# A change to a kernel

A Trainium2 kernel in raw Bass for eight cores. Each change is traced through the code before it is run; then its result is given, and at the end why.

## The inputs

From the reference program:

~~~python
D_MODEL = 1024
BATCH = 4
SEQ = 4096
DEPTH = 1
HEAD_DIM = 64
HEADS_PER_GROUP = D_MODEL // 128
ATT_GROUPS = ((128, 1), (512, 4), (2048, 16))
N_ATT_GROUPS = len(ATT_GROUPS)
N_ATT_HEADS = N_ATT_GROUPS * HEADS_PER_GROUP
ATT_WIDTH = N_ATT_HEADS * HEAD_DIM
ATT_OUT_WIDTH = HEADS_PER_GROUP * HEAD_DIM
ROT_DIM = HEAD_DIM // 4
ROPE_THETA = 500000.0
Q_BLOCK = 128
POOL_WINDOWS = (2, 4, 8, 16)
POOL_GROUPS = len(POOL_WINDOWS)
POOL_GROUP_WIDTH = D_MODEL // 8
POOL_WIDTH = POOL_GROUPS * POOL_GROUP_WIDTH
IN_WIDTH = 3 * ATT_WIDTH + POOL_WIDTH + 2 * D_MODEL
D_FF = -(-8 * D_MODEL // (3 * 256)) * 256
NORM_EPS = 1e-6
kernel_name = "hybrid_dilated_attn_pool_gated_block"
def setup_inputs(seed: int = 0) -> dict:
    key = jax.random.key(seed)
    ks = jax.random.split(key, 16)
    f32 = jnp.float32
    def dense(k, shape, fan_in):
        return jax.random.normal(k, shape, f32) * (fan_in ** -0.5)
    def gain(k, shape):
        return jnp.ones(shape, f32) + 0.02 * jax.random.normal(k, shape, f32)
    return {
        "x": jax.random.normal(ks[0], (BATCH, SEQ, D_MODEL), f32),
        "norm_mix": gain(ks[1], (DEPTH, D_MODEL)),
        "w_in": dense(ks[2], (DEPTH, D_MODEL, IN_WIDTH), D_MODEL),
        "w_pool_group": dense(ks[3], (DEPTH, POOL_GROUPS, POOL_GROUP_WIDTH, POOL_GROUP_WIDTH), POOL_GROUP_WIDTH),
        "pool_scale": gain(ks[4], (DEPTH, POOL_WIDTH)),
        "w_att_branch": dense(ks[5], (DEPTH, ATT_OUT_WIDTH, D_MODEL), ATT_OUT_WIDTH),
        "w_pool_branch": dense(ks[6], (DEPTH, POOL_WIDTH, D_MODEL), POOL_WIDTH),
        "w_out": dense(ks[7], (DEPTH, D_MODEL, D_MODEL), D_MODEL),
        "norm_ffn": gain(ks[8], (DEPTH, D_MODEL)),
        "w_ffn_gate": dense(ks[9], (DEPTH, D_MODEL, D_FF), D_MODEL),
        "w_ffn_up": dense(ks[10], (DEPTH, D_MODEL, D_FF), D_MODEL),
        "w_ffn_down": dense(ks[11], (DEPTH, D_FF, D_MODEL), D_FF),
        "norm_final": gain(ks[12], (D_MODEL,)),
    }
~~~

## The kernel

This version passes the check below. Parts that the changes do not touch are left out, as marked.

~~~python
import numpy as np
import concourse.bass as bass
import concourse.mybir as mybir
from concourse.bass_utils import run_bass_kernel_spmd
from contextlib import ExitStack
from dataclasses import dataclass, field
F32 = mybir.dt.float32
BF16 = mybir.dt.bfloat16
ALU = mybir.AluOpType
AF = mybir.ActivationFunctionType
D = 1024
S = 4096
NT = 2048
DFF = 2816
NJ = 22
EPS = 1e-6
GROUPS = ((128, 1), (512, 4), (2048, 16))
NBLK = (17, 20, 32)
BASE = 16512
UT_H, UT_O, ATT = 0, 8192, 16384
CST, MSK, ONE = 20480, 20608, 21120
A0 = 21248
QK_OFF = (A0, A0 + 3744, A0 + 7968)
V_OFF = (A0 + 2112, A0 + 6048, A0 + 11040)
ACC = A0 + 14112
WP = A0 + 18208
PT = A0 + 21280
RP, RPS, RT1, RT2 = A0 + 22816, A0 + 23584, A0 + 24352, A0 + 24736
TABO = A0 + 25120
NTMP = A0 + 28864
WP2 = A0 + 29888
POOLT = (WP2, A0 + 2048, A0 + 1024, A0)
MERGED, HT4, HT5 = A0 + 3744, A0 + 11936, A0 + 18208
SIG, M12, RING = ACC, ACC + 2048, (TABO, TABO + 2208)
WO = (A0 + 3072, A0 + 24352, A0 + 26656, A0 + 28864, A0 + 29376, A0 + 30912, A0 + 31424, MSK)
ACTT, RS2 = 8192, 19456
FT, SQ2 = ACC, A0
WGU = (TABO, A0 + 3744, A0 + 5792)
WD = (A0 + 7840, A0 + 28192)
SIL = A0 + 10656
OST = (A0 + 27168, A0 + 27680, A0 + 2048, A0 + 2560)
LQK = (4224, 4608, 6144)
TOFF = (0, 2112, 4416)
PIECES = ((2048, 512), (2560, 512), (3072, 512), (3584, 512), (1536, 512), (1024, 512), (512, 512), (0, 512))
LAG, TURN = 15, 5
ADDS = dict(
    one=dict(one=1), vones=dict(vones=1),
    sqa=dict(sq_a=1), sqd=dict(sq_d=1), norm=dict(filled=1, root=2, u=8),
    qk=dict(filled=1, out_a=1), va=dict(filled=1, out_a=1), vd=dict(filled=1, out_d=1),
    gather=dict(rin=32, rps=80), turn=dict(rt=3), back=dict(rout=16, rope=32),
    scores=dict(scored=1, exp=1, masked=1), wsum=dict(summed=1), acc=dict(acc=1), div=dict(den=3, att=2),
    zhalo=dict(filled=1, out_a=4), z=dict(filled=1, out_a=1), zedge=dict(zedge=1), poolmm=dict(filled=1, out_a=1),
    pool=dict(pool=0), gate=dict(filled=1), tanh=dict(out_a=1), yp=dict(filled=1, out_d=1),
    light=dict(branched=1, gm=2), branches=dict(branched=2, gm=3),
    ht=dict(htin=64), zw=dict(zw=16),
    out=dict(outd=1, ht=1), sumsq=dict(sq2a=1), addsq=dict(sq2d=1), mean=dict(stat=1), root2=dict(root2=2),
    ft=dict(ft=1), gu=dict(fg=1, fu=1, sil=1, actt=1), down=dict(downd=1, ht=1), sq7=dict(sq7=1),
    mean2=dict(stat=1), fin=dict(fin=1), hg=dict(hg=1), hgmul=dict(hgm=1))
EMPTIED = dict(norm=("root", 1), qk=("out_a", 0), va=("out_a", 0), vd=("out_d", 0), scores=("exp", 0), acc=("acc", 0),
               zhalo=("out_a", 0), z=("out_a", 0), poolmm=("out_a", 0), tanh=("out_a", 0), yp=("out_d", 0),
               light=("gm", 1), yA=("gm", 2), yP=("gm", 1), out=("ht", 0), root2=("root2", 1), down=("ht", 0),
               sil=("sil", 0), actt=("actt", 0))
# ... lines 63 to 78 left out
class Plan:
    def __init__(self):
        self.order, self.count = [], dict.fromkeys((s for a in ADDS.values() for s in a), 0)
# ... lines 82 to 85 left out
        self.n_item, self.since, self.need, self.even = 0, 0, 1, None
# ... lines 87 to 101 left out
    def put(self, kind, banks=(), **kw):
        it = Item(kind, banks=tuple(banks), **kw)
        it.held = tuple(self.stood[b] for b in it.banks if self.stood[b] is not None)
        for sem, k in ADDS.get(kind, {}).items():
            self.count[sem] += k
        it.at = {**self.count, **self.marks}
        for b in it.banks:
            self.stood[b] = (kind, it)
        self.order.append(it)
        return it
    def emptied_by(self, it, kind, by):
        for b in it.banks:
            if self.stood[b] is not None and self.stood[b][1] is it:
                self.stood[b] = (kind, by)
    def take(self):
        b = 8 - self.nbanks + self.nbank % self.nbanks if self.nbanks > 2 else 4 + self.nbank % 2
        self.nbank += 1
        return (b,)
    def tile(self, u, typ, m, part="own", src=None):
        return lambda: self.put("qk", self.take(), u=u, c=typ, m=m, part=part, src=self.source(src))
    def vtile(self, u, blocks, src=None, on_act=False):
        def emit():
            on_dve = u < 2 and not on_act
            it = self.put("vd" if on_dve else "va", self.take(), u=u, ref=blocks, src=self.source(src))
            self.marks["v_d" if on_dve else "v_a", u] = self.count["out_d" if on_dve else "out_a"]
            return it
        return emit
    def side_by_side(self, items):
        for item in items:
            self.run(item)
        items = self.order[-len(items):]
        for it in items:
            it.side = items
    def source(self, src):
        return self.normed[src] if isinstance(src, int) else src
    def halo(self, u, m=0, src=None):
        return self.tile(u, 1, m, "halo", src)
    def unit_items(self, u):
        items = [self.tile(u, typ, m) for typ in range(2) for m in range(4)]
        items += [self.halo(u, m) for m in range(4 if u % 3 == 2 else 1)]
        blocks = v_blocks(u % 3)
        return items + [self.vtile(u, blocks[b:b + 4]) for b in range(0, len(blocks), 4)], len(items)
    def pair_mode(self, on):
        self.nbanks, self.nbank = 2 if on else 4, 0
    def finish_due(self):
        if self.due and self.norm_q:
            self.put_div()
        self.due = False
    def put_div(self):
        sp, c = self.norm_q.pop(0)
        self.put("div", u=sp, c=c)
    def scores(self, u, s, k=0):
        it = self.put("scores", (0, 1) if k == 0 else (6, 7), u=u, m=s, k=k, c=self.nstep % 3)
        self.nstep += 1
        self.pend.append(it)
    def weighted(self):
        sc = self.pend.pop(0)
        s = sc.m
        self.put("wsum", () if s % 2 else (2, 3), u=sc.u, m=s, ref=sc)
        if s % 2:
            acc = self.put("acc", u=sc.u, m=s // 2)
            self.stood[2] = self.stood[3] = ("acc", acc)
            if sc.u % 3 == 2 and s == 7:
                self.norm_q += [(sc.u // 3, c) for c in range(4)]
    def do_step(self):
        self.finish_due()
        if self.nbanks == 2:
            while self.pend:
                self.weighted()
            for k in range(2):
                self.scores(*self.steps.pop(0), k)
            self.since, self.need = 0, 3
        else:
            if len(self.pend) > 1:
                self.weighted()
            u, s = self.steps.pop(0)
            self.scores(u, s)
            self.since, self.need = 0, 1 + s % 2 if self.even is None else self.even
        self.due = True
    def turn(self):
        _, u, j = self.turns.pop(0)
        self.put("turn", u=u, m=j)
        if j == 3:
            self.put("back", u=u)
    def finish_turns(self):
        while self.turns:
            self.turn()
    def run(self, item, u_done=None):
        it = item()
        self.n_item += 1
        if u_done is not None:
            self.to_gather.append(u_done)
        if self.to_gather and not self.turns:
            v = self.to_gather.pop(0)
            self.put("gather", u=v)
            self.turns += [(self.n_item + TURN + (j if v else 0), v, j) for j in range(4)]
            self.ready[v] = self.n_item + (LAG if v else 14)
        while self.turns and self.turns[0][0] <= self.n_item:
            self.turn()
        self.since += 1
        if self.since == 2:
            self.finish_due()
        if self.since >= self.need and self.steps:
            r = self.ready[self.steps[0][0]]
            if r is not None and r <= self.n_item:
                if self.steps[0] == (0, 0):
                    self.pair_mode(True)
                self.do_step()
        return it
    def retire(self, u):
        while self.steps and self.steps[0][0] <= u:
            self.do_step()
        while self.pend and self.pend[0].u <= u:
            self.weighted()
    def squares(self, i, c0=0, c1=8, half=-1):
        out = []
        for c in range(c0, c1):
            on_dve = c % 2 if half >= 0 else False
            out.append(self.put("sqd" if on_dve else "sqa", m=i, c=c, k=half))
        return out
    def norm(self, i, sq, half=-1):
        self.normed[i] = self.put("norm", self.take(), m=i, k=half, ref=sq, after=self.normed[i - 2] if i > 1 else None)
        if i == 5:
            self.marks["u5"] = self.count["u"]
        return self.normed[i]
    def front(self):
# ... lines 228 to 238 left out
        def half_items(h, src):
            return [self.tile(0, typ, h, "half", src) for typ in range(2)] + [self.vtile(0, b0[2 * h:2 * h + 2], src)]
        def of(u, m):
            return [self.tile(u, 0, m, src=m), self.tile(u, 1, m, src=m),
                    self.vtile(u, b0[4 * m:4 * m + 4] if u == 0 else b1[m:16:4], m, u == 0)]
        def squares(i):
            sq[i] = self.squares(i)
        def norm(i):
            self.norm(i, sq[i])
            if i < 4:
                for k in range(2):
                    self.put("x", m=i + 3, k=k)
# ... lines 251 to 281 left out
        self.put("tab", u=1)
        self.run(a[2])
        self.run(a[5])
        norm(4)
        squares(5)
        self.side_by_side(b[0:2] + b[3:5])
        self.run(self.halo(0, 0, 4), 0)
        for k in range(2):
            self.put("x", m=7, k=k)
        self.run(b[2])
        self.run(b[5])
        norm(5)
        self.run(self.vtile(0, b0[16:17], 4, True))
        squares(6)
        self.run(self.halo(1, 0, 4), 1)
        self.run(self.vtile(1, b1[16:20], 4, True))
        self.pair_mode(False)
        far = [self.tile(2, typ, m) for typ in range(2) for m in range(4)]
        far += [self.halo(2, m, 7 - m) for m in (3, 2)]
        far += [self.vtile(2, b2[k:k + 4]) for k in range(0, 16, 4)]
        far += [self.halo(2, m, 7 - m) for m in (1, 0)]
# ... lines 303 to 322 left out
            if u + 3 < 12:
                self.put("wp", u=u + 3)
            if u == 9:
                for gz in range(3):
                    self.put("zw", c=gz)
            if u == 10:
                self.put("zw", c=3)
                self.put("wpg")
    def pooled(self, z):
        while any(p.m == z.m for p in self.b1_pend):
            self.pool_mm()
        k = z.c + 2 + (2 if z.m == 0 else 0)
        self.count["pool"] += k
        p = self.put("pool", c=z.c, m=z.m, n=k, ref=z, after=self.pre_at.get(z.m))
        self.b1_pend.append(p)
        self.pooled_at[z.c, z.m] = p
    def pool_mm(self):
        p = self.b1_pend.pop(0)
        self.pre_at[p.m] = self.put("poolmm", self.take(), c=p.c, m=p.m, ref=p)
        self.marks["poolt"] = self.count["out_a"]
    def z_item(self, gz, tg):
        def emit():
            if len(self.b1_pend) > 2:
                self.pool_mm()
            it = self.put("z", self.take(), c=gz, m=tg, after=self.edge_at.get(gz))
            if tg < 3:
                self.edge_at[gz] = self.put("zedge", c=gz, m=tg, ref=it)
            self.late.append(it)
            return it
        return emit
    def tanh(self, g):
        self.tanh_at[g.m, g.k] = self.put("tanh", m=g.m, k=g.k, ref=g)
        self.emptied_by(g, "tanh", self.tanh_at[g.m, g.k])
    def gate_item(self, n, held=None):
        def emit():
            g = self.put("gate", self.take(), m=n // 2, k=n % 2)
            if held is None:
                self.tanh(g)
            else:
                held.append(g)
            return g
        return emit
    def yp_item(self, it, bank=None):
        def emit():
            self.yp_at[it] = self.put("yp", (bank,) if bank else self.take(), m=it)
        return emit
    def merge_front(self):
        self.retire(8)
        items, nqk = self.unit_items(11)
        for item in items[8:12] + items[16:20]:
            self.run(item)
        self.finish_turns()
        self.pair_mode(False)
        self.put("zhalo", self.take())
        self.late, self.b1_pend, self.pooled_at, self.pre_at = [], [], {}, {}
        late = self.late
        self.put("gates", c=0)
        self.put("ab", c=0)
        self.put("pb", c=0)
        own, vown = items[0:8], items[12:16]
        for item in own[0:4]:
            self.run(item)
        self.retire(9)
        z = [self.z_item(gz, tg) for gz in (3, 2, 1, 0) for tg in range(4)]
        self.later = []
        g = self.g = [self.gate_item(n, self.later if 8 <= n < 12 else None) for n in range(16)]
        mix = [x_ for k in range(4) for x_ in (own[4 + k], z[k])] + [x_ for k in range(4) for x_ in (vown[k], z[4 + k])]
        mix += [x_ for k in range(4) for x_ in (g[k], z[8 + k])] + [x_ for k in range(3) for x_ in (z[12 + k], g[4 + k])]
        mix += [z[15]]
        self.even = 3
        for k, item in enumerate(mix):
            prev = late.pop(0) if late else None
            done = self.run(item, 11 if item is own[7] else None)
            if item is vown[3]:
                self.wp_last = done
            if prev:
                self.pooled(prev)
            if k == 18:
                self.finish_turns()
                self.put("gates", c=1)
                self.put("ab", c=1)
                self.put("pb", c=1)
            if self.steps and self.steps[0][0] == 11:
                self.even = 0
        left = [g[7]]
        while late:
            self.run(left.pop(0))
            self.pooled(late.pop(0))
        while self.b1_pend or self.steps:
            if self.steps:
                self.do_step()
            if self.b1_pend:
                self.pool_mm()
            if left:
                left.pop(0)()
        self.put("gates", c=2)
        while self.pend:
            self.weighted()
        for it in range(4):
            self.yp_item(it)()
        self.put("pb", c=2)
    def gates(self, it):
        s = it % 2
        gs = [self.put("gate", (4 * s + k,), m=it, k=k) for k in range(2)]
        for g in gs:
            self.tanh(g)
    def branches(self, it):
        s = it % 2
        b = self.branch_at[it] = self.put("branches", (4 * s + 2, 4 * s + 3), m=it)
        self.stood[4 * s + 2], self.stood[4 * s + 3] = ("yA", b), ("yP", b)
# ... lines 433 to 438 left out
        for it in range(32):
# ... lines 440 to 475 left out
    def sumsq(self, c, m, n, k, end=7):
        self.put("sumsq", c=c, m=m, n=n, k=k, ref=self.ht_at[c, m], after=self.sqf_at[c % 2] if c else None)
        if c:
            add = self.sqf_at[c % 2] = self.put("addsq", c=c, m=m, n=n, k=k, part="end" if c == end else "",
                                                after=self.sqo_at[k])
            if c == end:
                self.summed_at = add
# ... lines 483 to 486 left out
        for tg in range(4):
# ... lines 488 to 504 left out
    def mean(self, k, bank):
        self.stat_at = self.sqo_at[k] = self.put("mean", (bank,), k=k, src=self.summed_at)
    def root2(self, k):
        m = self.stat[k] if self.stat else self.stat_at
        self.root_at[k] = self.put("root2", k=k, ref=m, after=self.ft_at[k])
        self.emptied_by(m, "root2", self.root_at[k])
    def put_ft(self, m, c):
        self.ft_at[m % 2] = self.put("ft", m=m, c=c, ref=self.root_at[m % 2])
    stat = None
    def norm_parts(self, tg0):
        self.stat = [None, None]
        def squares(tg, c):
            for x_ in (c, c + 1):
                self.sumsq(x_, tg0 + tg, 512, tg)
        def sums(tg):
            self.mean(tg, 4 + tg)
            self.stat[tg] = self.stat_at
        return [x_ for tg in range(2) for x_ in [lambda tg=tg, c=c: squares(tg, c) for c in range(0, 8, 2)]
                + [lambda tg=tg: sums(tg)]]
# ... lines 524 to 556 left out
        for tg in range(2):
# ... lines 558 to 561 left out
        def fin():
            dc, t0, n, r = fin_q.pop(0)
            self.fin_at[r.k] = self.put("fin", c=dc, m=t0, n=n, ref=r, k=fk[0])
            fk[0] += 1
        def roots(pi, t0, n):
            m = self.sqo_at[0] = self.put("mean2", (pi % 2,), k=pi, n=n, src=self.summed_at)
            r = self.put("root2", k=pi % 2, n=n, ref=m, src=self.fin_at[pi % 2])
            self.emptied_by(m, "root2", r)
            if pi < 3:
                fin_q.extend((dc, t0, n, r) for dc in range(8))
            return r
# ... lines 573 to 594 left out
    def __init__(self, eng):
        self.eng, self.met = eng, {}
    def wait_ge(self, sem, value):
        if value > self.met.get(id(sem), 0):
            self.met[id(sem)] = value
            self.eng.wait_ge(sem, value)
def held_value(held):
    kind, it = held
    sem, early = EMPTIED[kind]
    return sem, it.at[sem] - early
class Memory:
    def __init__(self, nc, es):
        self.nc, self.es, self.nview = nc, es, 0
        def dram(name, shape, dt=F32, kind="ExternalInput"):
            return nc.dram_tensor(name, list(shape), dt, kind=kind).ap()
# ... lines 610 to 615 left out
        ps_s = es.enter_context(nc.psum_tensor("ps_s", [128, 1024], F32))
        ps_o = es.enter_context(nc.psum_tensor("ps_o", [128, 1024], F32))
        ps_p = es.enter_context(nc.psum_tensor("ps_p", [128, 2048], F32))
# ... lines 619 to 632 left out
        self.vs = [bf("v", V_OFF[g], NBLK[g] * 192).rearrange("p (b k) -> p b k", k=192) for g in range(3)]
        self.acc2 = f32("acc", ACC, 4096).rearrange("p (e t) -> p e t", e=2)
        self.pts = [bf("pt", PT + 512 * i, 1024) for i in range(3)]
        self.rp, self.rps, self.rt1, self.rt2 = bf("rp", RP, 1536), bf("rps", RPS, 1536), f32("rt", RT1, 384), f32("rt", RT2, 384)
        self.ntm = [f32("ntm", NTMP + 512 * i, 512) for i in range(2)]
        self.zw = [bf("zw", WP + 512 * gz, 1024).rearrange("p (c n) -> p c n", c=8) for gz in range(4)]
        self.wpgv = bf("wpgs", WP + 2048, 512)
        self.zbuf = [[f32("zbuf", (2 * i + k) * 528, 528) for k in range(2)] for i in range(4)]
        self.tab2 = [f32("ta", 4224 + 528 * i, 528) for i in range(2)]
        self.t16 = f32("t16", 5280, 16)
        self.pre = [bf("pre", 5296 + i * 256, 512) for i in range(4)]
        self.poolt = [bf("poolt", o, 2048) for o in POOLT]
        self.merged = bf("merged", MERGED, 8 * 2048).rearrange("p (c t) -> p c t", c=8)
        self.gate_w = [[bf(("ga", "gp")[k], o + 512 * k, 1024).rearrange("p (c n) -> p c n", c=8) for k in range(2)] for o in RING]
        self.branch_w = [[bf(("ab", "pb")[k], o + 1024 + 256 * k, 512).rearrange("p (c n) -> p c n", c=4) for k in range(2)] for o in RING]
        self.sig = [[f32("sig", SIG + (2 * i + k) * 512, 512) for k in range(2)] for i in range(2)]
        self.m12 = [[f32("m12", M12 + (2 * i + k) * 512, 512) for k in range(2)] for i in range(2)]
        self.sigl = [[f32("sigl", o + 512 * k, 512) for k in range(2)]
                     for o in (6320, 3168, 2112, 1056, 0, 4224, MERGED + 2048, MERGED + 3072)]
# ... lines 652 to 668 left out
    def f32(self, name, off, n):
        return self._at(name, off, n, F32)
    def bf(self, name, off, n):
        return self._at(name, off, n, BF16)
    def _at(self, name, off, n, dt):
        self.nview += 1
        return self.nc.alloc_sbuf_tensor_at(f"{name}_{self.nview}", [128, n], dt, offset=BASE + 4 * off)[:, :]
    def semaphores(self, names):
        for n in names:
            self.sem[n] = self.es.enter_context(self.nc.semaphore(n))
    def u_of(self, i, half=-1):
        t0, n = PIECES[i]
        if half >= 0:
            t0, n = t0 + 256 * half, 256
        return self.uth[:, :, t0:t0 + n] if t0 < 2048 else self.uto[:, :, t0 - 2048:t0 - 2048 + n]
    def x_of(self, i, half=-1):
        return self.piece[i] if half < 0 else self.half[half]
DMA_SEMS = ["cst"] + [f"x{i}" for i in range(8)] + [f"x{i}b" for i in range(8)] + ["msk", "wpg", "rin", "rps", "rout", "rope", "zw", "htin"] + \
# ... lines 687 to 689 left out
def x_landed(i, c=0, half=-1):
    if i == 0:
        return "x0b" if half == 1 else "x0"
    return f"x{i}b" if c >= 4 else f"x{i}"
def tile_of(w, o, c, n):
    return w[:, o:o + c * n].rearrange("p (c n) -> p c n", c=c)
def v_blocks(g):
    d = GROUPS[g][1]
    own = [(b, "own", b // (16 // d) + 128 * d * (b % (16 // d))) for b in range(16)]
    return own + [(16 + r, "halo", 2048 - 128 * d + r) for r in range(d)]
def step_blocks(g, s):
    if g == 1:
        r, q0 = s // 2, 2 * (s % 2)
        return [(4 * r + q, 4 * r + q - 1 if q else 16 + r) for q in (q0, q0 + 1)]
    if g == 0:
        return [(b, b - 1 if b else 16) for b in (2 * s, 2 * s + 1)]
    return [(b, 16 + b) for b in (2 * s, 2 * s + 1)]
def mask_of(mskv, g, s):
    o = 0 if g == 2 else (256 if (s == 0 or (g == 1 and s % 2 == 0)) else 512)
    return mskv[:, o:o + 512].unsqueeze(1).broadcast_to([128, 2, 512])
def own_dst(ap, d, m):
    if d == 1:
        return ap[:, 512 * m:512 * m + 512]
    w = 512 // d
    return ap.rearrange("p (r i) -> p r i", r=d)[:, :, w * m:w * m + w]
def by_residue(ap, d):
    return ap if d == 1 else ap.rearrange("p (i r) -> p r i", r=d)
def chunk_view(ap, g, m):
    if g == 0:
        return ap[:, :, 512 * m:512 * m + 512]
    if g == 1:
        return ap[:, :, m:2048:4]
    return ap.rearrange("p e (i r) -> p e r i", r=16)[:, :, 4 * m:4 * m + 4, :]
def chunk_cont(ap, g):
    return ap.rearrange("p (e r i) -> p e r i", e=2, r=4) if g == 2 else ap.rearrange("p (e t) -> p e t", e=2)
def qk_source(it):
    d = GROUPS[it.u % 3][1]
    if it.part == "half":
        return 128 * it.c, "own", 256 * it.m, 256
    if it.part == "own":
        return 128 * it.c, "own", 512 * it.m, 512
    if d == 16:
        return 128, "halo", 512 * it.m, 512
    return 128, "halo", 2048 - 128 * d, 128 * d
def qk_dest(qk, it):
    d = GROUPS[it.u % 3][1]
    if it.part == "half":
        return qk[:, 2048 * it.c + 256 * it.m:2048 * it.c + 256 * it.m + 256]
    if it.part == "own":
        return own_dst(qk[:, 2048 * it.c:2048 * it.c + 2048], d, it.m)
    if d == 16:
        return own_dst(qk[:, 4096:6144], d, it.m)
    return qk[:, 4096:4096 + 128 * d] if d == 1 else qk[:, 4096:4096 + 128 * d].rearrange("p (r i) -> p r i", r=d)
def turn_cols(it):
    g = it.u % 3
    h = LQK[g] // 16
    return h, slice(it.m * h, it.m * h + h), TOFF[g] + it.m * h, TOFF[g] + LQK[g] // 4 + it.m * h
def tensor_program(pe, plan, M):
    S, need = M.sem, Needs(pe)
    tokens = dict(own=M.uto, halo=M.uth)
    def bank_of(it, k=0):
        return M.bank[it.banks[k]]
    def free(it):
        for held in it.held:
            sem, value = held_value(held)
            need.wait_ge(S[sem], value)
    for it in plan.order:
        kind = it.kind
# ... lines 758 to 768 left out
        elif it.side is not None:
# ... lines 770 to 774 left out
            for c in range(8):
                need.wait_ge(S["u"], it.src.at["u"] - 7 + c)
                for one in it.side:
                    wcol, side, col, n = qk_source(one)
# ... lines 779 to 782 left out
        elif kind == "qk":
# ... lines 784 to 787 left out
            for c in range(8):
                if it.src is not None:
                    need.wait_ge(S["u"], it.src.at["u"] - 7 + c)
                mm = pe.matmul(bank_of(it)[:, 0:n], lhsT=w[:, c, wcol:wcol + 128], rhs=tokens[side][:, c, col:col + n],
                               start=c == 0, stop=c == 7)
            mm.then_inc(S["filled"], 1)
        elif kind in ("va", "vd"):
# ... lines 795 to 797 left out
            for i, (b, side, t0) in enumerate(it.ref):
                for c in range(8):
                    if it.src is not None:
                        need.wait_ge(S["u"], it.src.at["u"] - 7 + c)
                    mm = pe.matmul(bank_of(it)[:, i * 128:(i + 1) * 128], lhsT=tokens[side][:, c, t0:t0 + 127 * d + 1:d],
                                   rhs=w[:, c, 256:384], start=c == 0, stop=c == 7)
# ... lines 804 to 816 left out
        elif kind == "wsum":
            g, sc = it.u % 3, it.ref
            pt, v = M.pts[sc.c], M.vs[g]
            need.wait_ge(S["masked"], sc.at["masked"])
            need.wait_ge(S["out_a"], it.at.get(("v_a", it.u), 0))
            need.wait_ge(S["out_d"], it.at.get(("v_d", it.u), 0))
            need.wait_ge(S["vones"], g + 1)
            free(it)
# ... lines 825 to 842 left out
            free(it)
            for c in range(8):
                mm = pe.matmul(bank_of(it), lhsT=M.zw[it.c][:, c, :], rhs=M.uto[:, c, it.m * 512:it.m * 512 + 512],
                               start=c == 0, stop=c == 7)
            mm.then_inc(S["filled"], 1)
        elif kind == "poolmm":
            need.wait_ge(S["pool"], it.ref.at["pool"])
            need.wait_ge(S["wpg"], 16)
            free(it)
            mm = pe.matmul(bank_of(it), lhsT=M.wpgv[:, it.c * 128:it.c * 128 + 128], rhs=M.pre[it.m], start=True, stop=True)
            mm.then_inc(S["filled"], 1)
        elif kind == "gate":
            dc, tg = divmod(it.m, 4)
            need.wait_ge(S[f"gg{dc % 2}"], 32 * (dc // 2 + 1))
            free(it)
            for c in range(8):
                mm = pe.matmul(bank_of(it), lhsT=M.gate_w[dc % 2][it.k][:, c, :], rhs=M.uto[:, c, tg * 512:tg * 512 + 512],
                               start=c == 0, stop=c == 7)
            mm.then_inc(S["filled"], 1)
        elif kind == "yp":
            dc, tg = divmod(it.m, 4)
            need.wait_ge(S[f"pb{dc % 2}"], 16 * (dc // 2 + 1))
            need.wait_ge(S["out_a"], it.at["poolt"])
            free(it)
            for c in range(4):
# ... lines 868 to 903 left out
        elif kind == "mean":
            need.wait_ge(S["sq2d"], it.src.at["sq2d"])
            free(it)
            pe.matmul(bank_of(it), lhsT=M.onev, rhs=M.sqo[it.k], start=True, stop=True).then_inc(S["stat"], 1)
        elif kind == "gu":
            jb, jj = divmod(it.c, 2)
# ... lines 910 to 947 left out
        elif kind == "mean2":
            n = it.n
            need.wait_ge(S["sq2d"], it.src.at["sq2d"])
            free(it)
            pe.matmul(bank_of(it)[:, 0:n], lhsT=M.onev, rhs=M.sqo[0][:, 0:n], start=True, stop=False)
            need.wait_ge(S["sq7"], it.k + 1)
            pe.matmul(bank_of(it)[:, 0:n], lhsT=M.onev, rhs=M.sqo[1][:, 0:n], start=False, stop=True).then_inc(S["stat"], 1)
def ffn_slot(pp, jb):
    n = jb - 2 if pp == 0 else 9 + jb
    return n % 3, n // 3 + 1
def ffn_passed(pp, jb):
    n = (jb - 2 if pp == 0 else 9 + jb) - 3
    return 4 * (n + 3) if n < 9 else 44 + 4 * (n - 8)
def scalar_program(act, plan, M):
    S, need = M.sem, Needs(act)
    eps = M.cstv[:, 96:97]
    den_of = [(64, 128), (0, 64)]
    for it in plan.order:
        kind = it.kind
# ... lines 967 to 1038 left out
        elif kind == "tanh" and it.m < 8:
            need.wait_ge(S["filled"], it.ref.at["filled"])
            if 1 <= it.m < 5:
                need.wait_ge(S["pool"], plan.pooled_at[4 - it.m, 3].at["pool"])
            elif it.m == 5:
                need.wait_ge(S["pool"], it.at["pool"])
            elif it.m > 5:
                need.wait_ge(S["summed"], 8 * 11)
            act.activation(out=M.sigl[it.m][it.k], in_=M.bank[it.ref.banks[0]], func=AF.Tanh, scale=0.5).then_inc(S["out_a"], 1)
        elif kind == "tanh":
            need.wait_ge(S["filled"], it.ref.at["filled"])
            need.wait_ge(S["att"], 32)
            if it.m >= 10:
                need.wait_ge(S["gm"], plan.branch_at[it.m - 2].at["gm"] - 1)
            act.activation(out=M.sig[it.m % 2][it.k], in_=M.bank[it.ref.banks[0]], func=AF.Tanh, scale=0.5).then_inc(S["out_a"], 1)
        elif kind == "sumsq":
            in_ = M.ht[it.c][:, sumsq_cols(it)]
# ... lines 1056 to 1060 left out
            else:
                if it.after is not None:
                    need.wait_ge(S["sq2d"], it.after.at["sq2d"])
                act.activation(out=M.sqf[it.c % 2][:, 0:it.n], in_=in_, func=AF.Square).then_inc(S["sq2a"], 1)
        elif kind == "root2":
# ... lines 1066 to 1068 left out
            if it.after is not None:
                need.wait_ge(S["ft"], it.after.at["ft"])
            if it.src is not None:
                need.wait_ge(S["fin"], it.src.at["fin"])
            act.activation(out=r, in_=M.bank[it.ref.banks[0]][:, 0:n], func=AF.Ln, scale=1.0, bias=eps).then_inc(S["root2"], 1)
            need.wait_ge(S["root2"], it.at["root2"] - 1)
# ... lines 1075 to 1089 left out
def sumsq_cols(it):
    return slice(it.m, it.m + it.n) if it.m >= 1024 else slice(512 * it.m, 512 * it.m + 512)
def v_views(M, it):
    nb, b0 = len(it.ref), it.ref[0][0]
    by = it.ref[1][0] - b0 if nb > 1 else 1
    out = M.vs[it.u % 3][:, b0:b0 + by * (nb - 1) + 1:by, :].rearrange("p b (h k) -> p b h k", k=64)[:, :, 0:3:2, :]
    return out, M.bank[it.banks[0]][:, 0:nb * 128].rearrange("p (b h k) -> p b h k", b=nb, h=2)
def vector_program(dve, plan, M):
    S, need = M.sem, Needs(dve)
    for it in plan.order:
        kind = it.kind
# ... lines 1101 to 1119 left out
        elif kind == "vd":
            need.wait_ge(S["filled"], it.at["filled"])
            out, in_ = v_views(M, it)
            dve.tensor_copy(out=out, in_=in_).then_inc(S["out_d"], 1)
        elif kind == "turn":
            h, cols, cs, sn = turn_cols(it)
# ... lines 1126 to 1131 left out
            need.wait_ge(S["rt"], rt + 2)
            dve.tensor_tensor(out=M.rp[:, cols], in0=M.rt1[:, 0:h], in1=M.rt2[:, 0:h], op=ALU.add).then_inc(S["rt"], 1)
        elif kind == "scores":
            both = M.pts[it.c].rearrange("p (e k) -> p e k", e=2)
# ... lines 1136 to 1138 left out
        elif kind == "acc":
# ... lines 1140 to 1148 left out
            else:
                need.wait_ge(S["acc"], it.at["acc"] - 1)
                dve.tensor_tensor(out=av, in0=po, in1=av, op=ALU.add).then_inc(S["acc"], 1)
        elif kind == "div":
            cols = slice(512 * it.c, 512 * it.c + 512)
# ... lines 1154 to 1156 left out
                dve.tensor_tensor(out=M.att[pr, it.u, cols], in0=M.acc2[pr, e, cols], in1=M.ntm[it.c % 2][pr, :],
                                  op=ALU.mult).then_inc(S["att"], 1)
        elif kind == "pool":
            gz, tg, z = it.c, it.m, M.zbuf[it.c][it.m % 2]
            cur, lo, sh, done = z, 0, 1, it.at["pool"] - it.n
            need.wait_ge(S["out_a"], it.ref.at["out_a"])
            if tg:
                need.wait_ge(S["zedge"], it.ref.after.at["zedge"])
            need.wait_ge(S["pool"], done)
            for lvl in range(gz + 1):
                nxt, nlo = M.tab2[lvl % 2], lo + sh
                need.wait_ge(S["pool"], done)
                dve.tensor_tensor(out=nxt[:, nlo:528], in0=cur[:, nlo:528], in1=cur[:, nlo - sh:528 - sh],
                                  op=ALU.add).then_inc(S["pool"], 1)
                cur, lo, sh, done = nxt, nlo, 2 * sh, done + 1
            need.wait_ge(S["pool"], done)
            if it.after is not None:
                need.wait_ge(S["filled"], it.after.at["filled"])
            dve.scalar_tensor_tensor(out=M.pre[tg], in0=cur[:, 16:528], scalar=1.0 / 2 ** (gz + 1), in1=z[:, 16:528],
                                     op0=ALU.mult, op1=ALU.subtract).then_inc(S["pool"], 1)
            if tg == 0:
                need.wait_ge(S["pool"], done + 1)
                dve.tensor_tensor(out=M.t16, in0=cur[:, 16:32], in1=M.cstv[:, 28 + gz * 16:44 + gz * 16],
                                  op=ALU.mult).then_inc(S["pool"], 1)
                need.wait_ge(S["pool"], done + 2)
                dve.tensor_tensor(out=M.pre[0][:, 0:16], in0=M.t16, in1=z[:, 16:32], op=ALU.subtract).then_inc(S["pool"], 1)
        elif kind == "yp":
            need.wait_ge(S["filled"], it.at["filled"])
            need.wait_ge(S["out_a"], plan.tanh_at[it.m, 1].at["out_a"])
            dve.scalar_tensor_tensor(out=M.sigl[it.m][1], in0=M.sigl[it.m][1], scalar=1.0, in1=M.bank[it.banks[0]], op0=ALU.add,
                                     op1=ALU.mult).then_inc(S["out_d"], 1)
        elif kind == "light":
            dc, tg = divmod(it.m, 4)
            need.wait_ge(S["branched"], it.at["branched"])
            need.wait_ge(S["out_a"], plan.tanh_at[it.m, 0].at["out_a"])
            dve.scalar_tensor_tensor(out=M.sigl[it.m][0], in0=M.sigl[it.m][0], scalar=1.0, in1=M.bank[it.banks[0]], op0=ALU.add,
                                     op1=ALU.mult).then_inc(S["gm"], 1)
            need.wait_ge(S["gm"], it.at["gm"] - 1)
            need.wait_ge(S["out_d"], plan.yp_at[it.m].at["out_d"])
            dve.tensor_tensor(out=M.merged[:, dc, tg * 512:tg * 512 + 512], in0=M.sigl[it.m][0], in1=M.sigl[it.m][1],
                              op=ALU.add).then_inc(S["gm"], 1)
        elif kind == "branches":
            dc, tg = divmod(it.m, 4)
            s, gm = it.m % 2, it.at["gm"]
            need.wait_ge(S["branched"], it.at["branched"] - 1)
            need.wait_ge(S["out_a"], plan.tanh_at[it.m, 0].at["out_a"])
            if it.m >= 10:
                need.wait_ge(S["gm"], plan.branch_at[it.m - 2].at["gm"])
            dve.scalar_tensor_tensor(out=M.m12[s][0], in0=M.sig[s][0], scalar=1.0, in1=M.bank[it.banks[0]], op0=ALU.add,
                                     op1=ALU.mult).then_inc(S["gm"], 1)
            need.wait_ge(S["branched"], it.at["branched"])
            need.wait_ge(S["out_a"], plan.tanh_at[it.m, 1].at["out_a"])
            dve.scalar_tensor_tensor(out=M.m12[s][1], in0=M.sig[s][1], scalar=1.0, in1=M.bank[it.banks[1]], op0=ALU.add,
                                     op1=ALU.mult).then_inc(S["gm"], 1)
            need.wait_ge(S["gm"], gm - 1)
            dve.tensor_tensor(out=M.merged[:, dc, tg * 512:tg * 512 + 512], in0=M.m12[s][0], in1=M.m12[s][1],
                              op=ALU.add).then_inc(S["gm"], 1)
        elif kind == "out":
            h = M.ht[it.c][:, it.m * 512:it.m * 512 + 512]
            need.wait_ge(S["outd"], it.at["outd"])
            need.wait_ge(S["htin"], 512)
            dve.scalar_tensor_tensor(out=h, in0=M.bank[it.banks[0]], scalar=0.5, in1=h, op0=ALU.mult,
                                     op1=ALU.add).then_inc(S["ht"], 1)
        elif kind == "addsq":
            need.wait_ge(S["sq2a"], it.at["sq2a"])
            if it.c > 1:
                need.wait_ge(S["sq2d"], it.at["sq2d"] - 1)
            if it.part == "end":
                if it.after is not None:
                    need.wait_ge(S["stat"], it.after.at["stat"])
                out = M.sqo[it.k][:, 0:it.n]
            else:
                out = M.sqa[:, 0:it.n]
            dve.tensor_tensor(out=out, in0=M.sqa[:, 0:it.n], in1=M.sqf[it.c % 2][:, 0:it.n], op=ALU.add).then_inc(S["sq2d"], 1)
        elif kind == "ft":
            need.wait_ge(S["root2"], it.ref.at["root2"])
# ... lines 1233 to 1241 left out
        elif kind == "down":
            t0 = it.k if it.part else (2 * it.u + it.m) * 512
            h = M.ht[it.c][:, t0:t0 + it.n]
            need.wait_ge(S["downd"], it.at["downd"])
            dve.tensor_tensor(out=h, in0=M.bank[it.banks[0]][:, 0:it.n], in1=h, op=ALU.add).then_inc(S["ht"], 1)
        elif kind == "fin":
            k = it.k % 10
# ... lines 1249 to 1259 left out
def gpsimd_program(pool, plan, M):
    S, need = M.sem, Needs(pool)
    for it in plan.order:
        kind = it.kind
# ... lines 1264 to 1284 left out
            g = it.u % 3
            n = LQK[g]
            s = M.rout[it.u % 2, 0:32 * n]
            rows = s.rearrange("(q x) -> q x", x=n)
            need.wait_ge(S["rt"], it.at["rt"])
            pool.dma_start(out=s.rearrange("(p x) -> p x", x=n // 4), in_=M.rp[:, 0:n // 4]).then_inc(S["rout"], 16)
            need.wait_ge(S["rout"], 16 * (it.u + 1))
            for e in range(2):
                pool.dma_start(out=M.qk[g][64 * e:64 * e + 16, :], in_=rows[16 * e:16 * e + 16, :]).then_inc(S["rope"], 16)
        elif kind == "zw":
            need.wait_ge(S["filled"], it.at["filled"])
            pool.dma_start(out=M.zw[it.c], in_=tile_of(M.w_in, 36864 + 1024 * it.c, 8, 128)).then_inc(S["zw"], 16)
        elif kind == "wpg":
            pool.dma_start(out=M.wpgv, in_=M.wpg).then_inc(S["wpg"], 16)
        elif kind == "gates":
            dc = it.c
            if dc == 0:
                need.wait_ge(S["rt"], it.at["rt"])
            elif dc == 1:
# ... lines 1304 to 1343 left out
def sync_program(sp, plan, M):
    S, need = M.sem, Needs(sp)
    sp.dma_start(out=M.cstv, in_=M.cst).then_inc(S["cst"], 16)
    for it in plan.order:
        kind = it.kind
# ... lines 1349 to 1357 left out
        elif kind == "gather":
# ... lines 1359 to 1361 left out
            rows, fine = s.rearrange("(q x) -> q x", x=n), s.rearrange("(p x) -> p x", x=n // 4)
            need.wait_ge(S["out_a"], it.at["out_a"])
            for e in range(2):
                sp.dma_start(out=rows[16 * e:16 * e + 16, :], in_=M.qk[g][64 * e:64 * e + 16, :]).then_inc(S["rin"], 16)
# ... lines 1366 to 1396 left out
def build_program():
    nc = bass.Bass("TRN2", target_bir_lowering=False)
    plan = Plan()
    with ExitStack() as es:
        M = Memory(nc, es)
        M.semaphores(dict.fromkeys([*plan.count, *DMA_SEMS]))
        with nc.Block() as block:
            @block.tensor
            def _(pe):
                tensor_program(pe, plan, M)
            @block.scalar
            def _(act):
                scalar_program(act, plan, M)
            @block.vector
            def _(dve):
                vector_program(dve, plan, M)
            @block.gpsimd
            def _(pool):
                gpsimd_program(pool, plan, M)
            @block.sync
            def _(sp):
                sync_program(sp, plan, M)
    return nc
_NC_CACHE = {}
# ... lines 1421 to 1455 left out
    def tiled(w, cols, n):
        k = w.shape[0] // 128
        t = w[:, cols].reshape(k, 128, len(cols) // n, n).transpose(1, 2, 0, 3)
        return np.ascontiguousarray(t.reshape(128, -1))
# ... lines 1460 to 1487 left out
        for gz in range(4):
# ... lines 1489 to 1509 left out
~~~

## The check

Each version is built for the chip and then run in the instruction-level simulator with its race detector on. The run must end, and the outputs must be finite and agree with the reference within bounds. A version can fail by a data race, a semaphore race, a deadlock, NaN or inf, wrong values, a read of memory that it has not written, or a refusal by the build. The simulator fills memory that was never written with NaN and refuses most reads of bytes that still belong to an earlier tile.

## Change 1, to the kernel above

~~~diff
--- before.py
+++ after.py
@@ -50,7 +50,7 @@
     gather=dict(rin=32, rps=80), turn=dict(rt=3), back=dict(rout=16, rope=32),
     scores=dict(scored=1, exp=1, masked=1), wsum=dict(summed=1), acc=dict(acc=1), div=dict(den=3, att=2),
     zhalo=dict(filled=1, out_a=4), z=dict(filled=1, out_a=1), zedge=dict(zedge=1), poolmm=dict(filled=1, out_a=1),
-    pool=dict(pool=0), gate=dict(filled=1), tanh=dict(out_a=1), yp=dict(filled=1, out_d=1),
+    pool=dict(pool=0), sums=dict(sums=0), gate=dict(filled=1), tanh=dict(out_a=1), yp=dict(filled=1, out_d=1),
     light=dict(branched=1, gm=2), branches=dict(branched=2, gm=3),
     ht=dict(htin=64), zw=dict(zw=16),
     out=dict(outd=1, ht=1), sumsq=dict(sq2a=1), addsq=dict(sq2d=1), mean=dict(stat=1), root2=dict(root2=2),
@@ -288,9 +288,9 @@
         self.run(self.halo(0, 0, 4), 0)
         for k in range(2):
             self.put("x", m=7, k=k)
+        norm(5)
         self.run(b[2])
         self.run(b[5])
-        norm(5)
         self.run(self.vtile(0, b0[16:17], 4, True))
         squares(6)
         self.run(self.halo(1, 0, 4), 1)
@@ -329,16 +329,29 @@
                 self.put("zw", c=3)
                 self.put("wpg")
     def pooled(self, z):
-        while any(p.m == z.m for p in self.b1_pend):
+        if z.c == 2 or z.c == 1 and z.m < 3:
+            self.finish_sums()
+            self.count["sums"] += z.c + 1
+            self.summing.append(self.put("sums", c=z.c, m=z.m, n=z.c + 1, ref=z, src=self.pooled_at.get(self.sums_of)))
+            self.sums_of = z.c, z.m
+        else:
+            self.pool_item(z, z.c + 2 + (2 if z.m == 0 else 0))
+            self.finish_sums()
+    def pool_item(self, z, k, sums=None):
+        i = (2 * z.m + 1 - z.c % 2) % 4
+        while any(p.k == i for p in self.b1_pend):
             self.pool_mm()
-        k = z.c + 2 + (2 if z.m == 0 else 0)
         self.count["pool"] += k
-        p = self.put("pool", c=z.c, m=z.m, n=k, ref=z, after=self.pre_at.get(z.m))
+        p = self.put("pool", c=z.c, m=z.m, k=i, n=k, ref=z, src=sums, after=self.pre_at.get(i))
         self.b1_pend.append(p)
         self.pooled_at[z.c, z.m] = p
+    def finish_sums(self):
+        while self.summing:
+            it = self.summing.pop(0)
+            self.pool_item(it.ref, 3 if it.m == 0 else 1, it)
     def pool_mm(self):
         p = self.b1_pend.pop(0)
-        self.pre_at[p.m] = self.put("poolmm", self.take(), c=p.c, m=p.m, ref=p)
+        self.pre_at[p.k] = self.put("poolmm", self.take(), c=p.c, m=p.m, ref=p)
         self.marks["poolt"] = self.count["out_a"]
     def z_item(self, gz, tg):
         def emit():
@@ -375,6 +388,7 @@
         self.pair_mode(False)
         self.put("zhalo", self.take())
         self.late, self.b1_pend, self.pooled_at, self.pre_at = [], [], {}, {}
+        self.summing, self.sums_of = [], None
         late = self.late
         self.put("gates", c=0)
         self.put("ab", c=0)
@@ -383,11 +397,11 @@
         for item in own[0:4]:
             self.run(item)
         self.retire(9)
-        z = [self.z_item(gz, tg) for gz in (3, 2, 1, 0) for tg in range(4)]
+        z = [self.z_item(gz - k, tg) for gz in (3, 1) for tg in range(4) for k in range(2)]
         self.later = []
         g = self.g = [self.gate_item(n, self.later if 8 <= n < 12 else None) for n in range(16)]
         mix = [x_ for k in range(4) for x_ in (own[4 + k], z[k])] + [x_ for k in range(4) for x_ in (vown[k], z[4 + k])]
-        mix += [x_ for k in range(4) for x_ in (g[k], z[8 + k])] + [x_ for k in range(3) for x_ in (z[12 + k], g[4 + k])]
+        mix += [x_ for k in range(4) for x_ in (g[k], z[8 + k])] + [g[4], z[12], g[5]] + z[13:15]
         mix += [z[15]]
         self.even = 3
         for k, item in enumerate(mix):
@@ -404,10 +418,11 @@
                 self.put("pb", c=1)
             if self.steps and self.steps[0][0] == 11:
                 self.even = 0
-        left = [g[7]]
+        left = [g[6], g[7]]
         while late:
             self.run(left.pop(0))
             self.pooled(late.pop(0))
+        self.finish_sums()
         while self.b1_pend or self.steps:
             if self.steps:
                 self.do_step()
@@ -639,6 +654,7 @@
         self.wpgv = bf("wpgs", WP + 2048, 512)
         self.zbuf = [[f32("zbuf", (2 * i + k) * 528, 528) for k in range(2)] for i in range(4)]
         self.tab2 = [f32("ta", 4224 + 528 * i, 528) for i in range(2)]
+        self.tabg = [f32("tg", o, 528) for o in (7344, WP + 2304)]
         self.t16 = f32("t16", 5280, 16)
         self.pre = [bf("pre", 5296 + i * 256, 512) for i in range(4)]
         self.poolt = [bf("poolt", o, 2048) for o in POOLT]
@@ -849,7 +865,7 @@
             need.wait_ge(S["pool"], it.ref.at["pool"])
             need.wait_ge(S["wpg"], 16)
             free(it)
-            mm = pe.matmul(bank_of(it), lhsT=M.wpgv[:, it.c * 128:it.c * 128 + 128], rhs=M.pre[it.m], start=True, stop=True)
+            mm = pe.matmul(bank_of(it), lhsT=M.wpgv[:, it.c * 128:it.c * 128 + 128], rhs=M.pre[it.ref.k], start=True, stop=True)
             mm.then_inc(S["filled"], 1)
         elif kind == "gate":
             dc, tg = divmod(it.m, 4)
@@ -1163,7 +1179,10 @@
             if tg:
                 need.wait_ge(S["zedge"], it.ref.after.at["zedge"])
             need.wait_ge(S["pool"], done)
-            for lvl in range(gz + 1):
+            if it.src is not None:
+                need.wait_ge(S["sums"], it.src.at["sums"])
+                cur = M.tabg[gz % 2]
+            for lvl in range(gz + 1 if it.src is None else 0):
                 nxt, nlo = M.tab2[lvl % 2], lo + sh
                 need.wait_ge(S["pool"], done)
                 dve.tensor_tensor(out=nxt[:, nlo:528], in0=cur[:, nlo:528], in1=cur[:, nlo - sh:528 - sh],
@@ -1172,14 +1191,14 @@
             need.wait_ge(S["pool"], done)
             if it.after is not None:
                 need.wait_ge(S["filled"], it.after.at["filled"])
-            dve.scalar_tensor_tensor(out=M.pre[tg], in0=cur[:, 16:528], scalar=1.0 / 2 ** (gz + 1), in1=z[:, 16:528],
+            dve.scalar_tensor_tensor(out=M.pre[it.k], in0=cur[:, 16:528], scalar=1.0 / 2 ** (gz + 1), in1=z[:, 16:528],
                                      op0=ALU.mult, op1=ALU.subtract).then_inc(S["pool"], 1)
             if tg == 0:
                 need.wait_ge(S["pool"], done + 1)
                 dve.tensor_tensor(out=M.t16, in0=cur[:, 16:32], in1=M.cstv[:, 28 + gz * 16:44 + gz * 16],
                                   op=ALU.mult).then_inc(S["pool"], 1)
                 need.wait_ge(S["pool"], done + 2)
-                dve.tensor_tensor(out=M.pre[0][:, 0:16], in0=M.t16, in1=z[:, 16:32], op=ALU.subtract).then_inc(S["pool"], 1)
+                dve.tensor_tensor(out=M.pre[it.k][:, 0:16], in0=M.t16, in1=z[:, 16:32], op=ALU.subtract).then_inc(S["pool"], 1)
         elif kind == "yp":
             need.wait_ge(S["filled"], it.at["filled"])
             need.wait_ge(S["out_a"], plan.tanh_at[it.m, 1].at["out_a"])
@@ -1291,6 +1310,20 @@
             need.wait_ge(S["rout"], 16 * (it.u + 1))
             for e in range(2):
                 pool.dma_start(out=M.qk[g][64 * e:64 * e + 16, :], in_=rows[16 * e:16 * e + 16, :]).then_inc(S["rope"], 16)
+        elif kind == "sums":
+            cur, lo, sh, done = M.zbuf[it.c][it.m % 2], 0, 1, it.at["sums"] - it.n
+            need.wait_ge(S["out_a"], it.ref.at["out_a"])
+            if it.m:
+                need.wait_ge(S["zedge"], it.ref.after.at["zedge"])
+            if it.src is not None:
+                need.wait_ge(S["pool"], it.src.at["pool"])
+            for lvl in range(it.c + 1):
+                nxt, nlo = M.tabg[lvl % 2], lo + sh
+                if done:
+                    need.wait_ge(S["sums"], done)
+                pool.tensor_tensor(out=nxt[:, nlo:528], in0=cur[:, nlo:528], in1=cur[:, nlo - sh:528 - sh],
+                                   op=ALU.add).then_inc(S["sums"], 1)
+                cur, lo, sh, done = nxt, nlo, 2 * sh, done + 1
         elif kind == "zw":
             need.wait_ge(S["filled"], it.at["filled"])
             pool.dma_start(out=M.zw[it.c], in_=tile_of(M.w_in, 36864 + 1024 * it.c, 8, 128)).then_inc(S["zw"], 16)
~~~

### Trace

1. The diff, hunk by hunk.
 - `ADDS` gains `sums=dict(sums=0)`, a new semaphore.
 - `front`: `norm(5)` moves ahead of `run(b[2])` and `run(b[5])`, which changes bank order from `take()`.
 - `pooled` splits: (c=2, all m) and (c=1, m<3) become a `sums` item plus a short `pool`. `pre` slots are now indexed by `i=(2*m+1-c%2)%4`, carried in `k`.
 - `merge_front`: `z` order, `mix` and `left` change.
 - `Memory`: `tabg` at word offsets 7344 and WP+2304, 528 words each.
 - Tensor: `poolmm` reads `M.pre[it.ref.k]`.
 - Vector: `pool` may take `cur = M.tabg[gz % 2]`.
 - GpSimd: a new `sums` branch with `pool.tensor_tensor`.

2. Moved `norm(5)`. Could something need it later? `squares(5)` is put before `side_by_side`, and `x` m=7 keeps its place before the norm. `normed[5]` and the mark `u5` get the same values, since only norms add to `u`. The bank from `take()` is covered by `held`, built in `put` from `stood`. `b` was built before this hunk; whichever source it holds, its waits use that item's own `at["u"]`. All waits still point backwards in plan order. The ACT and DVE norm bodies are left out; nothing printed breaks.

3. Order of the new `z`: (3,0),(2,0),(3,1),(2,1),(3,2),(2,2),(3,3),(2,3),(1,0),(0,0),(1,1),(0,1),(1,2),(0,2),(1,3),(0,3). `mix` indices: z0..z7 at 1,3,...,15; g0,z8,g1,z9,g2,z10,g3,z11 at 16 to 23; g4,z12,g5,z13,z14,z15 at 24 to 29.

4. Plan run by hand, with pool totals.
 - idx 2: pool(3,0), slot 0, total 7.
 - idx 4: sums(2,0), sums total 3.
 - idx 6: pool(3,1), slot 2, 12; then pool(2,0), slot 1, 15.
 - idx 7: `z` finds three pending and puts poolmm(3,0).
 - idx 8: sums(2,1), total 6.
 - idx 10: pool(3,2), slot 0, 20, after poolmm(3,0); pool(2,1), slot 3, 21.
 - idx 12: sums(2,2), 9. idx 14: pool(3,3), slot 2, 26; pool(2,2), slot 1, 27.
 - idx 16: sums(2,3), 12. idx 18: pool(2,3), slot 3, 28; sums(1,0), 14.
 - idx 20: pool(0,0), slot 1, 32, its `while` first flushing poolmm(2,2); pool(1,0), slot 0, 35.
 - idx 22: sums(1,1), 16. idx 24: pool(0,1), slot 3, 37; pool(1,1), slot 2, 38.
 - idx 26: sums(1,2), 18. idx 28: pool(0,2), slot 1, 40; pool(1,2), slot 0, 41.
 - idx 29: pool(1,3), slot 2, 44, after flushing poolmm(1,1). Then g6, then pool(0,3), slot 3, 46.
 
 One entry is left in `late`, so `left=[g6,g7]` loses g6 there and g7 inside the following loop, which runs because `b1_pend` is not empty.

5. Can a `pre` slot be overwritten while a matmul has yet to read it? Each reuse above has its poolmm already put, and `after=self.pre_at.get(i)` gives `need.wait_ge(S["filled"], it.after.at["filled"])`. The Trainium skill states matmuls complete in program order, so that count suffices. The reader uses the same `k`. Closed.

6. Counts of `sums`. `count["sums"] += z.c + 1` comes before `put`, so `at` includes it; `done = at - n` is 0, 3, 6, 9, 12, 14, 16. GpSimd increments c+1 times, matching. The semaphore is created through `plan.count`. Only GpSimd raises it and only DVE raises `pool`, so neither wait has a second source.

7. Levels. For c=2 the writes go to `tabg[0][1:]`, `tabg[1][3:]`, `tabg[0][7:]`, ending in slot 0 = 2%2. For c=1: `tabg[0][1:]`, `tabg[1][3:]`, ending in slot 1 = 1%2. Reads start at `nlo-sh` = 0, 1, 3, exactly the prior written start. DVE reads `cur[:, 16:528]`, all written. Between levels `wait_ge(S["sums"], done)` stands; the skill's warning about consecutive Pool instructions is met by it.

8. Could the next `sums` overwrite `tabg` before DVE has read it? `src=pooled_at.get(self.sums_of)`: sums(2,1) at idx 8 finds pool(2,0), put at idx 6, and waits pool 15, which includes the three m=0 instructions. For sums(1,0), `finish_sums` puts pool(2,3) first; the wait is 28. For sums(1,2) pool(1,1) exists with 38. Closed; the reverse direction is `wait_ge(S["sums"], it.src.at["sums"])`.

9. Inputs of `sums`. `out_a >= it.ref.at["out_a"]` covers the z copy and zhalo, and `zedge` of `ref.after` covers columns 0:16 for m>0. For refilling `zbuf`, z(2,2) is put at idx 11 while pool(2,0) stands at idx 6; z(1,2) at 25 with pool(1,0) at 20; z(1,3) at 28 with pool(1,1) at 24. Edges: zedge(2,1) at 7 after pool(2,0) at 6, zedge(2,2) at 11 after pool(2,1) at 10, zedge(1,1) at 21 after 20, zedge(1,2) at 25 after 24. Each such pool waits for its sums, so a wait on `pool` covers GpSimd too. The ACT lines for `z` and the `zedge` lines are left out.

10. Bytes of `tabg`. Words 7344 to 7872: `sigl[0]` is 6320 to 7344 and ends exactly there; `pre` ends at 6320; `actt` starts at 8192. The area belonged to `uth`, whose last reads (unit 11 halos, zhalo) precede z on PE, and `sums` waits behind z's `out_a`. WP+2304 to 2832: `wpgv` is WP+2048 to 2304, and `PT` begins at WP+3072. The former weights there were read by earlier PE work, since the passing code already loads `zw[3]` and `wpgv` beside it. Is a later owner a danger? If the `ht` chunks are packed from HT5 as the offsets suggest, the chunk at WP+2048 holds `wpgv` as well, so its load must already wait for the last poolmm, which follows every `sums`. That load's lines are left out.

11. Tanh into `sigl`. g2 (m=1) waits pool 26, put at idx 14, before idx 20. g4 (m=2) waits 28, put at 18; pool(2,3) itself waited for sums, so GpSimd's reads of `zbuf[2]` are over. g6 (m=3) waits 44, put at idx 29, just before g6. This is why g6 moved; all point backwards, so no cycle forms. m=4 waits 46.

12. Engine legality. GpSimd operands are all fp32 SBUF; no PSUM. Same-engine neighbours on GpSimd are `zw`, `gates` and DMAs, whose printed waits are also on earlier plan items. DVE's `done` chain still orders `tab2` and `t16`. The first writes of `pre[k]` and the m=0 patch use the same `it.k`.

13. Weighing. The arithmetic is unchanged, slots and counts agree, and all waits point backwards. The riskiest new access is GpSimd writing `tabg` while DVE may read it, closed by `need.wait_ge(S["pool"], it.src.at["pool"])`. What remains is unseen code for `z`, `zedge` and `ht`. The forecast is a pass.

Verdict before the run: it passes the check (chance of passing: 83 in 100).

### Result

The version passed the check. It also gave the right result on a Trainium2 chip.

## Why change 1 passed

A near version failed with a data race:

~~~text
RaceCondition: Single-core race (core 0)
READ(tg_47_89) without proper synchronization with prior op WRITE(tg_47_89) which is Pool instruction #78, but this READ is only synchronized with Pool instructions through #77.
Prior Instruction I-13423 :  PL TensorTensor out=[dt.float32@tg_47_89_set+1:[[528, 128], [1, 527]]] in=[dt.float32@zbuf_39_81_set+1:[[528, 128], [1, 527]], dt.float32@zbuf_39_81_set:[[528, 128], [1, 527]]] op=AluOpType.add  update:S[sums]++1
[cut]
~~~

From that version to this one (the hunks that bear on the fault; 7 others are left out):

~~~diff
--- before.py
+++ after.py
@@ -330,7 +330,6 @@
                 self.put("wpg")
     def pooled(self, z):
-        while any(p.m == z.m for p in self.b1_pend):
-            self.pool_mm()
         if z.c == 2 or z.c == 1 and z.m < 3:
+            self.finish_sums()
             self.count["sums"] += z.c + 1
             self.summing.append(self.put("sums", c=z.c, m=z.m, n=z.c + 1, ref=z, src=self.pooled_at.get(self.sums_of)))
~~~

The easiest place to break is where two `sums` items follow each other with no full `pool` between them: z(2,3), then z(1,0). `self.finish_sums()` at the head of that branch puts pool(2,3) first. `src=self.pooled_at.get(self.sums_of)` then finds it, and GpSimd waits for `pool` 28 before it rewrites `tabg[0]`.

The near version lacks that line. There pool(2,3) is not yet put when sums(1,0) is created, so the lookup gives None and `if it.src is not None` skips the wait. DVE's pool(2,3) waits only for `sums` 12, while the first level of sums(1,0) raises it to 13.

The message fits. The views are numbered in order of creation, and a write from column 1 is level 0, so `tg_47` is `tabg[0]`. `tab2` then takes 45 and 46, and `zbuf` 37 to 44, so `zbuf_39` is `zbuf[1][0]`, the input of sums(1,0) and of sums(1,2); of the two, only sums(1,0) comes directly after the `sums` count of 12. The reader, likely pool(2,3)'s `cur[:, 16:528]`, is ordered through #77 only, one instruction short of the write.

The rule comes from the code and the message: a slot may be rewritten by another engine only when that engine is synchronized with its last reader, here through a wait.

The trace in hindsight. The forecast was right. Step 8 decided it: "`finish_sums` puts pool(2,3) first; the wait is 28" is exactly what the near version lacked. Recounted: `pool` 7, 12, 15, 20, 21, 26, 27, 28, 32, 35, 37, 38, 40, 41, 44, 46; `sums` 3, 6, 9, 12, 14, 16, 18; the `pre` slots and `mix` indices agree. Step 2 (norm bodies), step 9 (ACT `z`, `zedge`) and step 10 (the `ht` packing, a guess) rested on left-out lines. The passing check settles those doubts for the simulator's run; the chip gave the right result.

To carry over. When work on a shared scratch buffer moves to another engine and the wait on its last reader is looked up in the plan, check at each back-to-back use that the reader has been put before the lookup, since a missing entry silently drops the wait.
